# A change to a kernel

A Trainium2 kernel in raw Bass. Each change is traced through the code before it is run; then its result is given, and at the end why.

## The inputs

From the reference program:

~~~python
D_MODEL = 2048
BATCH = 1
SEQ = 256
DEPTH = 2
CHUNK = 64
EPS = 1e-6
A_BLOCK = 128
A_GROUPS = 4
A_WIDTH = D_MODEL // 2
A_GROUP_DIM = A_WIDTH // A_GROUPS
B_WINDOWS = (2, 4, 8, 16)
B_GROUPS = len(B_WINDOWS)
B_WIDTH = D_MODEL // 2
B_GROUP_DIM = B_WIDTH // B_GROUPS
EVEN_IN = 2 * A_WIDTH + B_WIDTH
EVEN_MIX = A_WIDTH + B_WIDTH
C_HEADS = 16
C_HEAD_DIM = 128
C_WIDTH = C_HEADS * C_HEAD_DIM
Q_BLOCK = 128
ODD_IN = 3 * C_WIDTH + C_HEADS
D_FF = 5632
CONV_WIDTH = 3
N_EVEN = (DEPTH + 1) // 2
N_ODD = DEPTH // 2
kernel_name = 'hybrid_gmlp_pool_fox_encoder'
_drawn_inputs = setup_inputs
def setup_inputs(seed: int = 0) -> dict:
    key = jax.random.key(seed)
    ks = jax.random.split(key, 20)
    f32 = jnp.float32
    def nrm(k, shape, scale):
        return jax.random.normal(k, shape, f32) * scale
    return {
        'x': nrm(ks[0], (BATCH, SEQ, D_MODEL), 1.0),
        'norm_mix_g': 1.0 + nrm(ks[1], (DEPTH, D_MODEL), 0.05),
        'norm_ffn_g': 1.0 + nrm(ks[2], (DEPTH, D_MODEL), 0.05),
        'final_norm_g': 1.0 + nrm(ks[3], (D_MODEL,), 0.05),
        'w_in_even': nrm(ks[4], (N_EVEN, D_MODEL, EVEN_IN), D_MODEL ** -0.5),
        'ln_v_g': 1.0 + nrm(ks[5], (N_EVEN, A_GROUPS, A_GROUP_DIM), 0.05),
        'ln_v_b': nrm(ks[6], (N_EVEN, A_GROUPS, A_GROUP_DIM), 0.02),
        'w_spatial': nrm(ks[7], (N_EVEN, A_GROUPS, A_BLOCK, A_BLOCK), A_BLOCK ** -0.5),
        'b_spatial': 1.0 + nrm(ks[8], (N_EVEN, A_GROUPS, A_BLOCK), 0.1),
        'w_pool': nrm(ks[9], (N_EVEN, B_GROUPS, B_GROUP_DIM, B_GROUP_DIM), B_GROUP_DIM ** -0.5),
        'pool_scale': 1.0 + nrm(ks[10], (N_EVEN, B_WIDTH), 0.1),
        'w_out_even': nrm(ks[11], (N_EVEN, EVEN_MIX, D_MODEL), EVEN_MIX ** -0.5),
        'w_in_odd': nrm(ks[12], (N_ODD, D_MODEL, ODD_IN), D_MODEL ** -0.5),
        'b_forget': jax.random.uniform(ks[13], (N_ODD, C_HEADS), f32, 1.0, 5.0),
        'w_out_odd': nrm(ks[14], (N_ODD, C_WIDTH, D_MODEL), C_WIDTH ** -0.5),
        'w_up': nrm(ks[15], (DEPTH, D_MODEL, 2 * D_FF), D_MODEL ** -0.5),
        'conv_w': nrm(ks[16], (DEPTH, CONV_WIDTH, 2 * D_FF), CONV_WIDTH ** -0.5),
        'conv_b': nrm(ks[17], (DEPTH, 2 * D_FF), 0.02),
        'w_down': nrm(ks[18], (DEPTH, D_FF, D_MODEL), D_FF ** -0.5),
    }
def setup_inputs(seed=0):
    import zlib
    import numpy as np
    out = dict(_drawn_inputs(seed))
    spreads = {}
    factors = {'ln_v_g': 3.074, 'ln_v_b': 7.312, 'conv_b': 3.409}
    for name, (base, spread) in spreads.items():
        noise = np.random.default_rng([zlib.crc32(name.encode()), seed]).standard_normal(out[name].shape)
        drawn = base * np.exp(spread * noise) if base else spread * noise
        out[name] = __import__('jax').numpy.asarray(drawn.astype(out[name].dtype))
    for name, factor in factors.items():
        out[name] = (out[name] * factor).astype(out[name].dtype)
    return out
~~~

## The kernel

This version passes the check below. Parts that the changes do not touch are left out, as marked.

~~~python
from contextlib import ExitStack
import concourse.bass as bass
from concourse import mybir
ALU = mybir.AluOpType
ACT = mybir.ActivationFunctionType
F32 = mybir.dt.float32
F32R = mybir.dt.float32r
AX_X = mybir.AxisListType.X
P = 128
RING = 4
LEAD = 3
PIECE = 2048
KC = 16
TOK = 256
# ... lines 15 to 20 left out
def build(nc, x_in, norm_mix_g, norm_ffn_g, final_norm_g, w_in_even, ln_v_g, ln_v_b, w_spatial,
          b_spatial, w_pool, pool_scale, w_out_even, w_in_odd, b_forget, w_out_odd, w_up, conv_w,
          conv_b, w_down, out, c_dram):
    D = x_in.shape[2]
    FF = w_down.shape[1]
    HEADS = b_forget.shape[1]
    FT = FF // P
    GROUP = 4
    NG = FT // GROUP
    AW = D // 2
    AG = ln_v_g.shape[1]
    GD = AW // AG
    assert (D, FF, GD, HEADS) == (2048, 5632, 256, 16) and x_in.shape[1] == TOK
# ... lines 34 to 40 left out
    N_MIX1 = N_FFN[0] + 12 * NG
    N_OUT1 = N_MIX1 + 48
    N_END = N_FFN[1] + 12 * NG
# ... lines 44 to 48 left out
    Q_FFN = [12, 12 + 4 * NG + 16]
    Q_MIX1 = 12 + 4 * NG
    A_OUT0, A_FFN, A_OUT1 = 0, [4, 4 + 4 * NG + 4], 4 + 4 * NG
# ... lines 52 to 54 left out
    X_READY = [0, A_OUT0, A_FFN[0] + 4 * (NG - 1), A_OUT1, A_FFN[1] + 4 * (NG - 1)]
    Q_READY = [0, Q_FFN[0], Q_MIX1, Q_FFN[1], Q_FFN[1] + 4 * NG]
# ... lines 57 to 63 left out
    with ExitStack() as ctx:
        def sb(name, shape, dt=F32):
            return ctx.enter_context(nc.sbuf_tensor(name, shape, dt))
        def sem(name):
            return ctx.enter_context(nc.semaphore(name))
        psT = ctx.enter_context(nc.psum_tensor("ps_turned", [P, 4, 512], F32))
        psA = ctx.enter_context(nc.psum_tensor("ps_straight", [P, 4, 512], F32))
        x = sb("x", [P, 2, D])
        H = sb("h_split", [P, KC, 2 * TOK], F32R)
        Y = sb("y_split", [P, KC, 2 * TOK], F32R)
        raw = sb("w_raw", [P, RING, PIECE])
        wh = sb("w_high", [P, RING, PIECE], F32R)
        wl = sb("w_low", [P, RING, PIECE], F32R)
# ... lines 77 to 81 left out
        rstdT = sb("rstd_rows", [P, TOK])
        small = sb("small", [P, 160])
        causal = sb("causal", [P, P])
        work = sb("work", [P, 5760])
        ssq = small[:, 0:8].rearrange("p (t n) -> p t n", t=2)
        ms, sd, rr, nt = (small[:, 8 + 2 * i:10 + 2 * i] for i in range(4))
        rstd = small[:, 16:18]
        vsum, vmu, vsq, vvar, vsd, vrr, vnt = (small[:, 24 + 8 * i:32 + 8 * i] for i in range(7))
        rmax, nmax, rsum, rinv = (small[:, 80 + 2 * i:82 + 2 * i] for i in range(4))
        cq = small[:, 88:152].rearrange("p (t h) -> p t h", t=2)
        w_row = small[:, 88:92]
        inv_count = small[:, 120:136]
        spare = work[:, 3584:4096].rearrange("p (m t) -> p m t", m=2)
# ... lines 95 to 113 left out
        bias = work[:, 4096:4864].rearrange("p (h k) -> p h k", h=2)
        f_wl = work[0:HEADS, 2064:2320]
        fl = work[0:HEADS, 2320:2576]
        fe = work[0:HEADS, 2576:2832]
        f_xl = work[0:HEADS, 4864:5120]
        sums = work[0:32, 4480:4736]
        cneg = work[0:HEADS, 4096:4352]
        probs = work[:, 4864:5248]
        wf_raw = work[:, 4864:5120]
        q_rstdT = work[:, 5248:5504]
        final_g = work[:, 0:2048]
# ... lines 125 to 130 stand in the diff
        s_gains = sem("mixer_gains_landed")
        s_rows = sem("rows_landed")
        s_conv = sem("conv_rows_landed")
        s_sp = sem("spatial_landed")
        s_bs = sem("spatial_bias_landed")
        s_wf = sem("forget_weights_landed")
        s_fg = sem("final_gain_landed")
        s_high = sem("high_ready")
        s_x_a = sem("first_half_of_x_chunk0_landed")
        s_raw_a = sem("first_half_of_piece0_landed")
        s_high_a = sem("first_half_of_piece0_high")
        s_turn_a = sem("first_half_of_chunk0_turned")
        s_turned_a = sem("first_half_of_chunk0_h_ready")
        s_low = sem("low_ready")
# ... lines 145 to 159 left out
        s_added = sem("panel_added")
        s_xadd = sem("x_added")
# ... lines 162 to 195 left out
        s_qk = sem("qk_ready")
        s_sc = sem("scores_done")
        s_scr = sem("scores_read")
        s_mx = sem("row_max_ready")
        s_exp = sem("exp_done")
        s_pr = sem("probs_ready")
        s_inv = sem("row_sums_inverted")
        s_ptc = sem("probs_turned")
        s_att = sem("att_done")
        s_atthi = sem("att_high")
# ... lines 206 to 213 stand in the diff
        s_fin1 = sem("scalar_part_ready")
        s_out = sem("out_stored")
        s_vc = sem("vector_chain")
        s_ac = sem("scalar_chain")
        def quad(w, q, c):
            return w[:, 4 * q:4 * q + 4, 512 * c:512 * c + 512]
        def half(w, k, c):
            return w[:, 8 * k:8 * k + 8, c:c + 256]
        def turned_bank(s, n, kk):
            if s in (1, 3) or (s, n) in ((0, 3), (2, 3)):
                return xT[n if s else 0][:, kk, :]
            return psT[:, 2 * (n % 2) + kk // 2, TOK * (kk % 2):TOK * (kk % 2) + TOK]
        block = ctx.enter_context(nc.Block())
        @block.sync
        def _(sp):
            def load(c, src, r=0):
                if not (isinstance(r, int) and c < RING):
                    sp.wait_ge(s_low, at(c - RING + 1, 12, r))
                kk = src.shape[1]
                sp.dma_start(raw[:, c % RING, :].rearrange("p (k n) -> p k n", k=kk), src)\
                    .then_inc(s_raw[c % RING], 16)
            piece0 = raw[:, 0, :].rearrange("p (k n) -> p k n", k=4)
            src = quad(W_IN0, 0, 2)
            sp.dma_start(x[:, :, 0:256], X_IN[:, :, 0:256]).then_inc(s_x_a, 16)
            sp.dma_start(x[:, :, 256:512], X_IN[:, :, 256:512]).then_inc(s_x[0], 16)
# ... lines 239 to 268 left out
            def load_ffn(l):
# ... lines 270 to 282 left out
                with sp.Fori(0, NG - 2) as r:
# ... lines 284 to 286 left out
                panels(B + 116, NG - 1, 0)
                panels(B + 120, NG - 1, 1)
                down(B + 124, NG - 2)
                down(B + 128, NG - 1)
            load_ffn(0)
            def load_heads(r):
                first = N_MIX1 - 12
                col = value(sp, at(2 * D - 512, 512, r))
                for q in range(4):
                    load(first + q, W_IN1[:, 4 * q:4 * q + 4, bass.ds(col, 512)], r)
                for pair in range(2):
                    for j in range(2):
                        col = value(sp, at(256 * pair + D * j - 512, 512, r))
                        for k in range(2):
                            load(first + 4 + 4 * pair + 2 * j + k, W_IN1[:, 8 * k:8 * k + 8, bass.ds(col, 256)], r)
            for n, (j, k) in enumerate(MIX1_FIRST):
                load(N_MIX1 + n, quad(W_IN1, k, 8) if j == "v" else half(W_IN1, k, 256 * (j // 2) + D * (j % 2)))
# ... lines 304 to 308 left out
            for t in range(2):
                for h, (c0, c1) in enumerate(OUT_PARTS):
                    sp.wait_ge(s_fin0, len(OUT_PARTS) * t + h + 1)
                    sp.dma_start(OUT[:, t, c0:c1], scaled[:, t, c0:c1]).then_inc(s_out, 16)
            sp.wait_ge(s_out, 2 * 16 * (len(OUT_PARTS) + 1))
        @block.gpsimd
        def _(pool):
# ... lines 316 to 331 left out
            diagonal = bias.rearrange("p h (b k) -> p h b k", b=3)[:, :, 0:3:2, :]
            def bias_tile(m, r=0):
# ... lines 334 to 336 left out
                pool.dma_start(bias[:, :, 0:P], heads[:, 0:P].unsqueeze(0).to_broadcast([P, 2, P]))\
                    .then_inc(s_bl, 16)
                pool.dma_start(bias[:, :, P:3 * P], heads.unsqueeze(0).to_broadcast([P, 2, TOK])).then_inc(s_bl, 16)
                pool.wait_ge(s_bl, at(32 * (m + 1), 32, r))
                for h in range(2):
                    ins = pool.tensor_tensor(diagonal[:, h], diagonal[:, h], causal[:, :].unsqueeze(1).to_broadcast([P, 2, P]), ALU.add)
# ... lines 343 to 347 left out
        def _(a):
            def fenced(ins, s, count):
                ins.then_inc(s, 1)
                a.wait_ge(s, count)
            chain = [0]
            def link(ins):
                chain[0] += 1
                fenced(ins, s_ac, chain[0])
            def high(c, r=0):
# ... lines 357 to 359 left out
                a.wait_ge(s_raw[s], at(16 * (c // RING + 1), 16 * 12 // RING, r))
                if not (isinstance(r, int) and c < RING):
                    a.wait_ge(s_used, at(c - RING + 1, 12, r))
                a.activation(wh[:, s, :], raw[:, s, :], ACT.Copy).then_inc(s_high, 1)
            def copy_low_half(q, slot, c, r=0, bank=None):
                if c is not None:
                    a.wait_ge(s_used, at(c + 1, 12, r))
                if not (isinstance(r, int) and q == 0):
                    a.wait_ge(s_added, at(q, 4, r))
                src = psT[:, 2 * slot:2 * slot + 2, TOK:] if bank is None else psA[:, bank:bank + 2, TOK:]
                fenced(a.activation(spare, src, ACT.Copy), s_spare, at(q + 1, 4, r))
            def squares(s, n):
# ... lines 372 to 375 left out
                else:
                    a.wait_ge(s_xadd, X_READY[s] + n + 1)
                    if n == 0:
                        a.wait_ge(s_added, Q_READY[s])
                for t in range(2):
                    ins = a.activation(spare.rearrange("p m t -> p (m t)"), x[:, t, 512 * n:512 * n + 512], ACT.Square,
                                       accum_out=ssq[:, t, n:n + 1])
# ... lines 383 to 407 left out
            a.activation(wh[:, 0, PIECE // 2:], raw[:, 0, PIECE // 2:], ACT.Copy).then_inc(s_high, 1)
# ... lines 409 to 412 left out
            def gelu_v(c):
# ... lines 414 to 416 left out
                for t in range(2):
                    for g in range(2):
                        i = 4 * t + 2 * c + g
                        ins = a.activation(z[:, t, 512 * c + GD * g:512 * c + GD * g + GD],
                                           psA[:, 2 * c + t, GD * g:GD * g + GD], ACT.Gelu,
                                           scale=rstd[:, t:t + 1], accum_out=vsum[:, i:i + 1])
                fenced(ins, s_z, c + 1)
            def z_squares(t):
                a.wait_ge(s_mu, 1)
                for g in range(AG):
                    i = 4 * t + g
                    ins = a.activation(pb[:, 0, 0:GD], z[:, t, GD * g:GD * g + GD], ACT.Square,
                                       bias=vmu[:, i:i + 1], accum_out=vsq[:, i:i + 1])
# ... lines 430 to 435 left out
            def yb_high(j):
                a.wait_ge(s_added, Q_WPOOL + j + 1)
# ... lines 438 to 489 left out
            def scale_last_tap(l, j, g, r=0):
# ... lines 491 to 494 left out
                for m in range(2):
                    i = at(2 * (j // 2) + m + 4 * g + FT * (j % 2), 4, r)
                    ins = a.activation(cc[j % 2][:, m, :], up[:, m, 2:], ACT.Identity,
                                       scale=taps[:, l, 2, bass.ds(i, 1)], bias=taps[:, l, 3, bass.ds(i, 1)])
# ... lines 499 to 509 left out
            def ffn(l):
# ... lines 511 to 546 left out
                c, g = B + 116, NG - 1
                for k in range(16):
# ... lines 549 to 555 left out
                    if l == 0 and k == 2:
                        a.wait_ge(s_yalo, 4)
                        a.dma_start(wf_raw.rearrange("p (k h) -> p k h", k=KC), W_IN1[:, :, 3 * D:3 * D + HEADS])\
                            .then_inc(s_wf, 16)
                        a.dma_start(bf, b_forget.rearrange("o h -> h o"), allow_slow_non_contiguous=True).then_inc(s_wf, 16)
                    if l == 0 and k == 10:
                        a.wait_ge(s_wf, 32)
                        twice = wf_raw.rearrange("p (k h) -> p k h", k=KC).unsqueeze(2).to_broadcast([P, KC, 2, HEADS])
                        fenced(a.activation(wf_split[:, :, 0:2 * HEADS].rearrange("p k (i h) -> p k i h", i=2), twice,
                                            ACT.Copy), s_wfs, 1)
# ... lines 566 to 575 left out
                    if k == 10 and l == 1:
                        a.wait_ge(s_actlo, 4 * NG)
                        a.dma_start(final_g, final_norm_g.unsqueeze(0).to_broadcast([P, D])).then_inc(s_fg, 16)
                    if l == 1 and k == 12:
                        link(a.activation(vsd, vvar, ACT.Sqrt))
# ... lines 581 to 583 left out
            def head_exp(hh, r=0):
                a.wait_ge(s_mx, at(hh + 1, 4, r))
                a.activation(probs[:, 0:P], probs[:, 0:P], ACT.Exp, bias=nmax[:, 0:1], accum_out=rsum[:, 0:1])
                fenced(a.activation(probs[:, P:3 * P], probs[:, P:3 * P], ACT.Exp, bias=nmax[:, 1:2],
                                    accum_out=rsum[:, 1:2]), s_exp, at(hh + 1, 4, r))
            def head_scale(hh, r=0):
                a.wait_ge(s_inv, at(hh + 1, 4, r))
                a.activation(probs[:, 0:P], probs[:, 0:P], ACT.Copy, scale=rinv[:, 0:1])
                fenced(a.activation(probs[:, P:3 * P], probs[:, P:3 * P], ACT.Copy, scale=rinv[:, 1:2]), s_pr,
                       at(hh + 1, 4, r))
            def head_high(hh, bank, r=0):
                a.wait_ge(s_att, at(hh + 1, 4, r))
                fenced(a.activation(Y[:, bass.ds(at(hh, 4, r), 1), 0:TOK].rearrange("p a t -> p (a t)"), bank[:, 0:TOK],
                                    ACT.Copy), s_atthi, at(hh + 1, 4, r))
            def heads_of_group(first, r=0):
                c = N_MIX1 + 12 * first
                for k in range(12):
# ... lines 601 to 608 left out
                    if first == 0 and k == 5:
                        a.wait_ge(s_f, 1)
                        a.activation(f_xl, psA[0:HEADS, 2, TOK:], ACT.Copy).then_inc(s_fT, 1)
                        fenced(a.activation(f_wl, psA[2 * HEADS:3 * HEADS, 2, 0:TOK], ACT.Copy), s_fT, 2)
                        a.wait_ge(s_fl, 1)
                        link(a.activation(fe, fe, ACT.Exp))
                        fenced(a.activation(fe, fe, ACT.Ln, bias=1.0), s_fe, 1)
                    if first and k in (0, 2, 4, 6):
                        head_high(hh - 4 + k // 2, psA[:, 3, :], r)
                    high(c + k + LEAD, r)
                    if k == 7:
# ... lines 620 to 624 left out
                        for t in range(2):
                            ins = a.activation(v[:, t, :], psA[:, t, :], ACT.Copy, scale=rstd[:, t:t + 1])
# ... lines 627 to 638 left out
                heads_of_group(1, r)
            for k in range(16):
                if k in (0, 2, 4, 6):
                    head_high(12 + k // 2, {0: psA[:, 3, :], 2: psT[:, 1, :]}.get(k, psT[:, 3, :]))
                if k in (10, 12, 15):
                    turned_high(3, {10: 0, 12: 1, 15: 2}[k])
                high(N_OUT1 + k + LEAD)
                if k in (1, 3):
                    head_exp(14 + k // 2)
                    head_scale(14 + k // 2)
# ... lines 649 to 654 stand in the diff
                fenced(a.activation(spare.rearrange("p m t -> p (m t)"), x[:, t, 512 * n:512 * n + 512], ACT.Square,
# ... lines 656 to 662 stand in the diff
                fenced(a.activation(scaled[:, t, 1408:D], scaled[:, t, 1408:D], ACT.Copy, scale=rstd[:, t:t + 1]),
# ... lines 664 to 675 stand in the diff
        def _(ve):
            def fenced(ins, s, count):
                ins.then_inc(s, 1)
                ve.wait_ge(s, count)
            chain = {"n": 0, "r": 0, "step": 0}
            def link(ins):
                chain["n"] += 1
                fenced(ins, s_vc, at(chain["n"], chain["step"], chain["r"]))
            def low(c, r=0):
                if isinstance(r, int) and c >= N_END:
                    return
                s = c % RING
                ve.wait_ge(s_high, at(c + 1, 12, r))
                if not (isinstance(r, int) and c < RING):
                    ve.wait_ge(s_used, at(c - RING + 1, 12, r))
                ve.tensor_tensor(wl[:, s, :], raw[:, s, :], wh[:, s, :].bitcast(F32), ALU.subtract).then_inc(s_low, 1)
            def add_halves(to, q, slot, r=0, bank=None):
                ve.wait_ge(s_spare, at(q + 1, 4, r))
                src = psT[:, 2 * slot:2 * slot + 2, 0:TOK] if bank is None else psA[:, bank:bank + 2, 0:TOK]
                fenced(ve.tensor_tensor(to, src, spare, ALU.add), s_added, at(q + 1, 4, r))
            def per_token(ap, factor):
                return ve.tensor_tensor(ap, ap, factor.unsqueeze(1).to_broadcast([P, 2, TOK]), ALU.mult)
            def split_low(y, src, high_done, count, signal):
                ve.wait_ge(high_done, count)
                fenced(ve.tensor_tensor(Y[:, y:y + 2, TOK:], src, Y[:, y:y + 2, 0:TOK].bitcast(F32), ALU.subtract),
                       signal, count)
            def turned_low(s, n):
                for kk in range(4):
# ... lines 704 to 706 left out
                    ins = ve.scalar_tensor_tensor(
                        out=H[:, k, TOK:], in0=turned_bank(s, n, kk),
                        scalar=cols[:, GAIN[s] + k:GAIN[s] + k + 1], in1=H[:, k, 0:TOK].bitcast(F32),
                        op0=ALU.mult, op1=ALU.subtract)
                    if s == 0 and n == 0 and kk == 1:
                        ins.then_inc(s_turned_a, 1)
                        ve.wait_ge(s_raw_a, 16)
                        fenced(ve.tensor_copy(wh[:, 0, 0:PIECE // 2], raw[:, 0, 0:PIECE // 2]), s_high_a, 1)
# ... lines 715 to 726 left out
            def add_to_x(i, n, c, r=0, sums=None):
                ve.wait_ge(s_used, at(c + 1, 12, r))
                for t in range(2):
                    xc = x[:, t, 512 * n:512 * n + 512]
                    ins = ve.tensor_tensor(xc, xc, psA[:, 2 * (i % 2) + t, :] if sums is None else sums[:, t, :], ALU.add)
                fenced(ins, s_xadd, at(i + 1, 4, r))
            def mean_square(s):
                ve.wait_ge(s_sq, 4 * s + 4)
                link(ve.tensor_reduce(ms, ssq, AX_X, ALU.add))
                fenced(ve.tensor_scalar(ms, ms, 1.0 / D, EPS, ALU.mult, ALU.add), s_ms, s + 1)
            def refined_rsqrt(out_, var, root_, y, t, last=None, count=1):
                link(ve.reciprocal(y, root_))
                link(ve.tensor_tensor(t, y, y, ALU.mult))
                link(ve.tensor_tensor(t, t, var, ALU.mult))
                link(ve.tensor_scalar(t, t, -0.5, 1.5, ALU.mult, ALU.add))
                ins = ve.tensor_tensor(out_, y, t, ALU.mult)
# ... lines 743 to 746 left out
            def rstd_columns(s):
                ve.wait_ge(s_sd, s + 1)
                refined_rsqrt(rstd, ms, sd, rr, nt, last=s_rstd, count=s + 1)
# ... lines 750 to 758 left out
            fenced(ve.tensor_copy(cols[:, 0:32], psA[:, 2, 0:32]), s_cols, 1)
# ... lines 760 to 764 left out
            def spatial_weights():
                for l in range(2):
                    ve.wait_ge(s_vec, l + 2)
                    if l == 0:
                        link(ve.tensor_copy(cols[:, 32:88], psT[:, 2, 8 * FT + 32:8 * FT + 88]))
                    link(ve.tensor_copy(taps[:, l, :, :], psT[:, 2 + l, 0:4 * 2 * FT].rearrange("p (j m) -> p j m", j=4)))
                ve.wait_ge(s_spT, 1)
                link(ve.tensor_copy(WT, psT[:, 0, :].rearrange("p (g t) -> p g t", g=AG)))
                fenced(ve.memset(WT[64:P, :, 0:64], 0.0), s_WT, 1)
                ve.tensor_reduce(w_row[0:64, :], w_sp[0:64, :, 0:64], AX_X, ALU.add)
                link(ve.tensor_reduce(w_row[64:P, :], w_sp[64:P, :, :], AX_X, ALU.add))
            ve.wait_ge(s_const, 4)
            def pool_windows(j):
# ... lines 778 to 783 left out
                for i in range(j + 1):
                    sh, dst = 1 << i, bufs[i % 2]
                    lo = 2 * sh if i < j else 16
                    link(ve.tensor_tensor(dst[:, :, lo:], src[:, :, lo:], src[:, :, lo - sh:272 - sh], ALU.add))
# ... lines 788 to 909 left out
            def ffn(l):
# ... lines 911 to 955 left out
                for k in range(16):
# ... lines 957 to 978 left out
                    if k >= 8 and not (l == 1 and k >= 12):
                        add_to_x(A_FFN[l] + 4 * (NG - 2) + k - 8, k % 4, c + k)
# ... lines 981 to 986 left out
            def head_logits(hh, bank, r=0):
                ve.wait_ge(s_sc, at(hh + 1, 4, r))
                ve.wait_ge(s_bias, at(hh // 2 + 1, 2, r))
                for t in range(2):
                    a0, a1 = (0, P) if t == 0 else (P, 3 * P)
                    ins = ve.scalar_tensor_tensor(out=probs[:, a0:a1], in0=bank[:, a0:a1],
                                                  scalar=cq[:, t, bass.ds(at(hh, 4, r), 1)], in1=bias[:, hh % 2, a0:a1],
                                                  op0=ALU.add, op1=ALU.add)
                fenced(ins, s_scr, at(hh + 1, 4, r))
                ve.tensor_reduce(rmax[:, 0:1], probs[:, 0:P], AX_X, ALU.max)
                link(ve.tensor_reduce(rmax[:, 1:2], probs[:, P:3 * P], AX_X, ALU.max))
                fenced(ve.tensor_scalar(nmax, rmax, -1.0, None, ALU.mult), s_mx, at(hh + 1, 4, r))
# ... lines 999 to 1011 left out
            def head_low(hh, bank, r=0):
                ve.wait_ge(s_atthi, at(hh + 1, 4, r))
                y = bass.ds(at(hh, 4, r), 1)
                fenced(ve.tensor_tensor(Y[:, y, TOK:].rearrange("p a t -> p (a t)"), bank[:, 0:TOK],
                                        Y[:, y, 0:TOK].rearrange("p a t -> p (a t)").bitcast(F32), ALU.subtract),
                       s_attlo, at(hh + 1, 4, r))
            def heads_of_group(first, r=0):
                c, hh = N_MIX1 + 12 * first, 4 * first
                for k in range(12):
# ... lines 1021 to 1031 left out
                    if first and k in (0, 2, 4, 6):
                        head_low(hh - 4 + k // 2, psA[:, 3, :], r)
# ... lines 1034 to 1036 left out
                    if h is not None:
                        head_logits(h, psA[:, 2, :], r)
                    if first == 0 and k == 5:
                        ve.wait_ge(s_fT, 2)
                        link(ve.tensor_tensor(fl, psA[0:HEADS, 2, 0:TOK], f_xl, ALU.add))
                        link(ve.tensor_tensor(fl, fl, f_wl, ALU.add))
                        link(ve.tensor_tensor(fl, fl, rstdT[0:HEADS, :], ALU.mult))
                        link(ve.tensor_scalar(fl, fl, bf, None, ALU.add))
                        fenced(ve.scalar_tensor_tensor(out=fe, in0=fl, scalar=-1.0, in1=fl, op0=ALU.mult, op1=ALU.min),
# ... lines 1046 to 1048 left out
                        link(ve.tensor_tensor_scan(sums[0:HEADS, :], fl, fe, 0.0, ALU.add, ALU.subtract))
# ... lines 1050 to 1052 left out
                        fenced(ve.tensor_scalar(cneg, sums[0:HEADS, :], -1.0, None, ALU.mult), s_cq, 1)
# ... lines 1054 to 1056 left out
                    if first == 0 and k == 2:
                        spread_rstd()
                        link(ve.tensor_scalar(q_rstdT, rstdT[:, :], float(P) ** -0.5, None, ALU.mult))
# ... lines 1060 to 1068 left out
            for k in range(16):
                if k in (0, 2, 4):
                    head_blocks(13 + k // 2)
                if k in (0, 2, 4, 6):
                    head_low(12 + k // 2, {0: psA[:, 3, :], 2: psT[:, 1, :]}.get(k, psT[:, 3, :]))
                if k in (1, 3):
                    head_logits(14 + k // 2, psT[:, 2, :])
# ... lines 1076 to 1080 left out
                if k in (7, 8, 11, 15):
                    c = {7: 0, 8: 1, 11: 2, 15: 3}[k]
                    add_to_x(A_OUT1 + c, c, N_OUT1 + k, sums=psT if c == 2 else None)
                if k in (7, 8, 9, 10, 12, 13):
                    c = {7: 0, 8: 0, 9: 1, 10: 1, 12: 2, 13: 2}[k]
                    turn_blocks(3, c, (0, 1) if k in (7, 9, 12) else (2, 3))
            ffn(1)
            def last_add(t, n):
                i = 4 * t + n
                ve.wait_ge(s_last, i + 1)
                xc = x[:, t, 512 * n:512 * n + 512]
                fenced(ve.tensor_tensor(xc, xc, (psT if t else psA)[:, n, :], ALU.add), s_xlast, i + 1)
                if i == 0:
                    ve.wait_ge(s_fg, 16)
# ... lines 1095 to 1108 stand in the diff
                link(ve.tensor_scalar(u, u, -0.5, 1.5, ALU.mult, ALU.add))
                fenced(ve.tensor_tensor(rstd[:, t:t + 1], y, u, ALU.mult), s_final, t + 1)
                for c0, c1 in OUT_PARTS:
                    chunk = scaled[:, t, c0:c1]
                    ve.tensor_scalar(chunk, chunk, rstd[:, t:t + 1], None, ALU.mult).then_inc(s_fin0, 1)
# ... lines 1114 to 1126 stand in the diff
            def turned_half(c, k, slot, acts, r=0, ps=psT):
                s = c % RING
                hi = wh[:, s, :].rearrange("p (k n) -> p k n", k=8)
                lo = wl[:, s, :].rearrange("p (k n) -> p k n", k=8)
                if k == 0:
                    pe.wait_ge(s_high, at(c + 1, 12, r))
                    wide_products(hi, k, slot, acts, False, ps)
                    pe.wait_ge(s_low, at(c + 1, 12, r))
                    ins = narrow_products(lo, k, slot, acts, False, ps)
                else:
                    pe.wait_ge(s_low, at(c + 1, 12, r))
                    narrow_products(lo, k, slot, acts, False, ps)
                    ins = wide_products(hi, k, slot, acts, False, ps)
                ins.then_inc(s_used, 1)
            def wide_products(hi, k, slot, acts, narrow_ran, ps=psT):
                for m in range(2):
                    for kk in range(8):
                        K = 8 * k + kk
                        ins = pe.matmul(ps[:, 2 * slot + m, :], hi[:, kk, P * m:P * m + P], acts[:, K, :],
                                        start=(K == 0 and not narrow_ran), stop=(K == KC - 1), skip_group_check=True)
                return ins
            def narrow_products(lo, k, slot, acts, opens, ps=psT):
                for m in range(2):
                    for kk in range(8):
                        K = 8 * k + kk
                        ins = pe.matmul(ps[:, 2 * slot + m, TOK:], lo[:, kk, P * m:P * m + P], acts[:, K, 0:TOK],
                                        start=(K == 0 and opens), stop=(K == KC - 1), skip_group_check=True)
                return ins
            def turned_panel(c, j, acts, r=0):
                slot = j % 2
                hi = [wh[:, (c + k) % RING, :].rearrange("p (k n) -> p k n", k=8) for k in range(2)]
                lo = [wl[:, (c + k) % RING, :].rearrange("p (k n) -> p k n", k=8) for k in range(2)]
                if j % 2 == 0:
                    for k in range(2):
                        pe.wait_ge(s_high, at(c + k + 1, 12, r))
                        wide_products(hi[k], k, slot, acts, False)
                    for k in range(2):
                        pe.wait_ge(s_low, at(c + k + 1, 12, r))
                        narrow_products(lo[k], k, slot, acts, False).then_inc(s_used, 1)
                else:
                    for k in range(2):
                        pe.wait_ge(s_low, at(c + k + 1, 12, r))
                        narrow_products(lo[k], k, slot, acts, True)
                    for k in range(2):
                        wide_products(hi[k], k, slot, acts, True).then_inc(s_used, 1)
            def straight_quad(c, slot, acts, k0, first, last, r=0, ps=psA):
                s = c % RING
                hi = wh[:, s, :].rearrange("p (k n) -> p k n", k=4)
                lo = wl[:, s, :].rearrange("p (k n) -> p k n", k=4)
                def product(t, kk, weights, al, begin, end):
                    a0 = P * t + (TOK if al else 0)
                    return pe.matmul(ps[:, 2 * slot + t, :], acts[:, k0 + kk, a0:a0 + P], weights[:, kk, :],
                                     start=begin, stop=end)
                pe.wait_ge(s_high, at(c + 1, 12, r))
                for t in range(2):
                    for kk in range(4):
                        product(t, kk, hi, False, first and kk == 0, False)
                        product(t, kk, hi, True, False, False)
                pe.wait_ge(s_low, at(c + 1, 12, r))
                for t in range(2):
                    for kk in range(4):
                        ins = product(t, kk, lo, False, False, last and kk == 3)
                ins.then_inc(s_used, 1)
            def transpose_x(s, n):
                if n < 2:
                    if s:
                        pe.wait_ge(s_added, Q_READY[s])
                else:
                    pe.wait_ge(s_turned, 4 * s + n - 1)
                if s:
                    pe.wait_ge(s_xadd, X_READY[s] + n + 1)
# ... lines 1198 to 1207 left out
            def warm(count):
                for _ in range(count):
                    pe.matmul(psA[:, 3, 0:P], ident[:, :], ones[:, :], start=True, stop=True)
            def first_quad():
                hi = wh[:, 0, :].rearrange("p (k n) -> p k n", k=4)
                lo = wl[:, 0, :].rearrange("p (k n) -> p k n", k=4)
                for kk in range(4):
# ... lines 1215 to 1217 left out
                    if kk == 2:
                        pe.wait_ge(s_turned, 1)
                        pe.wait_ge(s_high, 1)
                    for t in range(2):
                        for al in (0, TOK):
                            pe.matmul(psA[:, t, :], H[:, kk, al + P * t:al + P * t + P], hi[:, kk, :],
                                      start=(kk == 0 and al == 0), stop=False)
                pe.wait_ge(s_low, 1)
                for t in range(2):
                    for kk in range(4):
                        ins = pe.matmul(psA[:, t, :], H[:, kk, P * t:P * t + P], lo[:, kk, :], start=False, stop=False)
# ... lines 1229 to 1232 left out
            pe.transpose(psA[:, 2, 0:32], rows[0:32, :], ident[0:32, 0:32]).then_inc(s_vec, 1)
            transpose_x(0, 0)
            warm(5)
            for q in range(4):
                for c in range(2):
# ... lines 1238 to 1246 left out
                    if n == 4:
                        pe.wait_ge(s_rows, 16 * 4)
                        pe.transpose(psT[:, 2, 8 * FT:8 * FT + 88], rows, ident[0:88, 0:88])
                        pe.wait_ge(s_conv, 16 * 4)
                        for l in range(2):
                            for j in range(4):
                                ins = pe.transpose(psT[:, 2 + l, 2 * FT * j:2 * FT * j + 2 * FT], conv_rows[:, l, j, :],
# ... lines 1254 to 1256 left out
                        for g in range(AG):
                            ins = pe.transpose(psT[:, 0, P * g:P * g + P], w_sp[:, g, :], ident[:, :])
                        ins.then_inc(s_spT, 1)
            pe.wait_ge(s_WT, 1)
            for j in range(4):
                for k in range(2):
                    if j >= 2 and k == 0:
                        pe.wait_ge(s_added, Q_POOL + j - 1)
                    turned_half(N_POOL + 2 * j + k, k, j % 2, H)
            def pool_product(g):
                s = N_WPOOL % RING
                hi = wh[:, s, :].rearrange("p (k n) -> p k n", k=8)
                lo = wl[:, s, :].rearrange("p (k n) -> p k n", k=8)
                if g == 0:
                    pe.wait_ge(s_low, N_WPOOL + 1)
                    pe.wait_ge(s_z, 2)
                if g >= 2:
                    pe.wait_ge(s_added, Q_WPOOL + g - 1)
                pe.wait_ge(s_plo, g + 1)
                for m in range(2):
                    bank = psA[:, 2 * (g % 2) + m, :]
                    for kk in range(2):
                        K = 2 * g + kk
                        pe.matmul(bank, hi[:, K, P * m:P * m + P], Y[:, K, :], start=(kk == 0), stop=False,
                                  skip_group_check=True)
                        ins = pe.matmul(bank[:, TOK:], lo[:, K, P * m:P * m + P], Y[:, K, 0:TOK], start=False,
                                        stop=(kk == 1), skip_group_check=True)
                ins.then_inc(s_wp if g < 3 else s_used, 1)
            for j in range(4):
                for k in range(2):
# ... lines 1287 to 1289 left out
                    if k == 0:
                        pe.wait_ge(s_added, [Q_POOL + 3, Q_POOL + 4, Q_U[0] + 1, Q_U[1] + 1][j])
                    turned_half(N_U[j][k], k, j % 2, H)
                if j == 1:
                    pe.wait_ge(s_zn, 1)
                    pe.wait_ge(s_added, Q_WPOOL + 4)
                    for g in range(AG):
                        for m in range(2):
                            for b in range(2):
                                c0 = TOK * m + P * b
                                ins = pe.matmul(psA[:, g, c0:c0 + P], z[:, b, GD * g + P * m:GD * g + P * m + P],
                                                WT[:, g, :], start=(c0 == 0), stop=True, skip_group_check=True)
                    ins.then_inc(s_gate, 1)
            for n, (c, q) in enumerate(OUT0_ORDER):
                if n in (0, 4):
                    pe.wait_ge(s_ya, 2 + n // 2)
                if c >= 2 and n % 4 == 0:
                    pe.wait_ge(s_xadd, A_OUT0 + c - 1)
                if c == 0:
                    pe.wait_ge(s_yblo if q >= 2 else s_yalo, 2 * (q % 2) + 2)
                straight_quad(N_OUT0 + n, c % 2, Y, 4 * q, n % 4 == 0, n % 4 == 3)
            def panel(l, g, j, c, r=0):
                q = Q_FFN[l] + 4 * g + j
                if g or j >= 2 or not isinstance(r, int):
                    pe.wait_ge(s_added, at(q - 1, 4, r))
                turned_panel(c, j, H, r)
            def down(l, g, c, r=0, frm=0, transposes=False):
                if frm:
                    pe.wait_ge(s_actlo, 22 * l + 2 * g + 2)
                else:
                    pe.wait_ge(s_actlo, at(22 * l + 2 * g + 2, 2, r))
                for n in range(4):
                    i = A_FFN[l] + 4 * g + n
                    pe.wait_ge(s_xadd, at(i - 1, 4, r))
                    straight_quad(c + n, n % 2, Y, 4 * frm, True, True, r)
                    if transposes and n >= 1:
                        transpose_x(2, n - 1)
# ... lines 1327 to 1350 stand in the diff
                    pe.wait_ge(s_turned, 4 * s + 2 + 2 * k)
                    for j in range(4):
                        if k == 0:
                            pe.wait_ge(s_xadd, X_READY[s] + max(j + 1, 3))
                        turned_half(B + 4 * k + j, k, j % 2, H, ps=psA if j >= 2 else psT)
                with pe.Fori(0, NG - 2) as r:
                    panel(l, 1, 0, B + 8, r)
                    panel(l, 1, 1, B + 10, r)
                    down(l, 0, B + 12, r)
                    panel(l, 1, 2, B + 16, r)
                    panel(l, 1, 3, B + 18, r)
                for j in range(4):
                    panel(l, NG - 1, j, B + 116 + 2 * j)
                down(l, NG - 2, B + 124)
                if l == 0:
                    down(l, NG - 1, B + 128, frm=1, transposes=True)
# ... lines 1367 to 1369 left out
            def scores(hh, bank, group, r=0):
# ... lines 1371 to 1378 left out
                pe.matmul(bank[:, 0:P], qT[:, m, 0:P], kT[:, m, 0:P], start=True, stop=True, skip_group_check=True)
                pe.matmul(bank[:, P:3 * P], qT[:, m, P:TOK], kT[:, m, :], start=False, stop=True,
                          skip_group_check=True).then_inc(s_sc, 1)
            def attend(hh, bank, group, r=0):
# ... lines 1383 to 1387 left out
                pe.matmul(bank[:, 0:TOK], v[:, 0, f:f + P], probsT[:, 0:TOK], start=True, stop=False,
                          skip_group_check=True)
                pe.matmul(bank[:, P:TOK], v[:, 1, f:f + P], probsT[:, TOK:3 * P], start=False, stop=True,
                          skip_group_check=True).then_inc(s_att, 1)
            def forget_sums():
                pe.wait_ge(s_wfs, 2)
                pe.wait_ge(s_turned, 12)
                for k in range(KC):
                    ins = pe.matmul(psA[0:3 * HEADS, 2, :], wf_split[:, k, :], H[:, k, :], start=(k == 0),
                                    stop=(k == KC - 1))
                ins.then_inc(s_f, 1)
            SB, AB = psA[:, 2, :], psA[:, 3, :]
            def heads_of_group(first, r=0):
                c, hh = N_MIX1 + 12 * first, 4 * first
                for k in range(12):
                    if first == 0:
                        j, part = MIX1_FIRST[k]
                        pe.wait_ge(s_turned, 9 + min(k, 2) if k < 4 else 12)
                        if k == 0:
                            pe.wait_ge(s_xadd, A_FFN[0] + 4 * NG - 1)
                        if k == 4:
                            forget_sums()
                        if j == "v":
                            straight_quad(c + k, 0, H, 4 * part, part == 0, part == 3)
                        else:
                            if j >= 2 and part == 0:
                                pe.wait_ge(s_added, Q_MIX1 + j - 1)
                            turned_half(c + k, part, j % 2, H)
# ... lines 1416 to 1419 left out
                    else:
                        j = (k - 4) // 2
                        if k % 2 == 0:
                            pe.wait_ge(s_added, at(Q_MIX1 + 4 * first + j - 1, 4, r))
# ... lines 1424 to 1435 left out
            for n, (c, q) in enumerate(OUT1_ORDER):
# ... lines 1437 to 1441 left out
                if c == 3 and q == 0:
                    pe.wait_ge(s_xadd, A_OUT1 + 2)
                pe.wait_ge(s_attlo, 14 if n == 6 else 4 * q + 4)
                straight_quad(N_OUT1 + n, 0 if c == 2 else c % 2, Y, 4 * q, q == 0, q == 3, ps=psT if c == 2 else psA)
                if n in (0, 2):
                    scores(14 + n // 2, psT[:, 2, :], 3)
                if n in (1, 3, 5):
                    attend(13 + n // 2, psT[:, 1 if n == 1 else 3, :], 3)
# ... lines 1450 to 1468 left out
~~~

## The check

Each version is built for the chip and then run in the instruction-level simulator with its race detector on. The run must end, and the outputs must be finite and agree with the reference within bounds. A version can fail by a data race, a semaphore race, a deadlock, NaN or inf, wrong values, a read of memory that it has not written, or a refusal by the build. The simulator fills memory that was never written with NaN and refuses most reads of bytes that still belong to an earlier tile. The race detector takes semaphore waits and drains, with what follows from them, as order. Queue order serves between TensorE's matmuls and transposes, except in the row-tile case below; on another engine it does not order a compute instruction's write after an earlier compute instruction's read, whatever the distance. It also counts as data races, when nothing orders them, two engines on one PSUM bank and 32-partition quadrant, reads included; two matmuls from different row tiles of one tiling mode into one bank and quadrant; and two Pool instructions in which different Q7 cores both read or both write the same 16 partitions, the cores being counted from each operand's start partition. A wait on an engine's compute instruction covers its earlier compute instructions. Most reads of SBUF or PSUM bytes last written under another tensor's name are refused, padding included.

## Change 1, to the kernel above

~~~diff
--- before.py
+++ after.py
@@ -125,6 +125,7 @@
         xT = [work[:, c0:c0 + 1024].rearrange("p (k t) -> p k t", k=4) for c0 in (0, 1024, 2048, 4096)]
         scaled = raw[:, 0:2, :]
         part = small[:, 152:154]
+        last_half = small[:, 154:155]
         OUT_PARTS = [(0, 256), (256, 768), (768, 1408)]
         s_raw = [sem(f"raw_landed{i}") for i in range(RING)]
         s_x = [sem(f"x_landed{i}") for i in range(4)]
@@ -206,8 +207,10 @@
         s_attlo = sem("att_low")
         s_last = sem("last_sums_done")
         s_xlast = sem("last_sums_added")
+        s_begun = sem("second_token_tile_put_in_psum")
+        s_scaled = sem("second_token_tile_times_gain")
         s_sqlast = sem("last_squares_summed")
-        s_part = sem("first_three_mean_squares_ready")
+        s_part = sem("early_mean_squares_ready")
         s_sdlast = sem("final_root_ready")
         s_final = sem("final_rstd_ready")
         s_fin0 = sem("vector_part_ready")
@@ -649,6 +652,15 @@
                 if k in (8, 9, 12):
                     squares(3, {8: 0, 9: 1, 12: 2}[k])
             ffn(1)
+            def begin_sums(n):
+                a.wait_ge(s_xadd, A_FFN[1] + 4 * (NG - 2) + n + 1)
+                if n == 0:
+                    a.wait_ge(s_added, Q_FFN[1] + 4 * NG)
+                a.activation(psT[:, n, :], x[:, 1, 512 * n:512 * n + 512], ACT.Copy).then_inc(s_begun, 1)
+            def square_of_sums(i, n, c0, c1, total):
+                a.wait_ge(s_last, i + 1)
+                fenced(a.activation(spare.rearrange("p m t -> p (m t)")[:, 0:c1 - c0], psT[:, n, c0:c1], ACT.Square,
+                                    accum_out=total), s_sqlast, i + 1)
             def last_square(t, n):
                 i = 4 * t + n
                 a.wait_ge(s_xlast, i + 1)
@@ -656,7 +668,8 @@
                                     accum_out=ssq[:, t, n:n + 1]), s_sqlast, i + 1)
             def last_root(t):
                 a.wait_ge(s_part, t + 1)
-                fenced(a.activation(sd[:, t:t + 1], ssq[:, t, 3:4], ACT.Sqrt, bias=part[:, t:t + 1], scale=1.0 / D),
+                fenced(a.activation(sd[:, t:t + 1], last_half if t else ssq[:, t, 3:4], ACT.Sqrt, bias=part[:, t:t + 1],
+                                    scale=1.0 / D),
                        s_sdlast, t + 1)
             def finish(t):
                 a.wait_ge(s_final, t + 1)
@@ -664,12 +677,16 @@
                        s_fin1, t + 1)
                 a.dma_start(OUT[:, t, 1408:D], scaled[:, t, 1408:D]).then_inc(s_out, 16)
             for n in range(4):
+                begin_sums(n)
+            for n in range(4):
                 last_square(0, n)
             last_root(0)
-            last_square(1, 0)
+            square_of_sums(4, 0, 0, 512, ssq[:, 1, 0:1])
             finish(0)
-            for n in range(1, 4):
-                last_square(1, n)
+            for n in range(1, 3):
+                square_of_sums(4 + n, n, 0, 512, ssq[:, 1, n:n + 1])
+            square_of_sums(7, 3, 0, 256, ssq[:, 1, 3:4])
+            square_of_sums(8, 3, 256, 512, last_half)
             last_root(1)
             finish(1)
         @block.vector
@@ -1095,14 +1112,19 @@
                 ins = ve.tensor_tensor(scaled[:, t, 512 * n:512 * n + 512], xc, final_g[:, 512 * n:512 * n + 512], ALU.mult)
                 if n == 3:
                     link(ins)
-            def three_mean_squares(t):
-                ve.wait_ge(s_sqlast, 4 * t + 3)
-                link(ve.tensor_reduce(part[:, t:t + 1], ssq[:, t, 0:3], AX_X, ALU.add))
+            def gain_times_sums(i, n, c0, c1):
+                ve.wait_ge(s_last, i + 1)
+                fenced(ve.tensor_tensor(scaled[:, 1, 512 * n + c0:512 * n + c1], psT[:, n, c0:c1],
+                                        final_g[:, 512 * n + c0:512 * n + c1], ALU.mult), s_scaled, i - 3)
+            def early_mean_squares(t):
+                early = 4 * t + 3 + t
+                ve.wait_ge(s_sqlast, early)
+                link(ve.tensor_reduce(part[:, t:t + 1], ssq[:, t, 0:3 + t], AX_X, ALU.add))
                 fenced(ve.tensor_scalar(part[:, t:t + 1], part[:, t:t + 1], 1.0 / D, EPS, ALU.mult, ALU.add), s_part, t + 1)
             def finish(t):
                 y, m, u = rr[:, t:t + 1], ms[:, t:t + 1], nt[:, t:t + 1]
-                ve.wait_ge(s_sqlast, 4 * t + 4)
-                link(ve.tensor_scalar(m, ssq[:, t, 3:4], 1.0 / D, part[:, t:t + 1], ALU.mult, ALU.add))
+                ve.wait_ge(s_sqlast, 4 + 5 * t)
+                link(ve.tensor_scalar(m, last_half if t else ssq[:, t, 3:4], 1.0 / D, part[:, t:t + 1], ALU.mult, ALU.add))
                 ve.wait_ge(s_sdlast, t + 1)
                 link(ve.reciprocal(y, sd[:, t:t + 1]))
                 link(ve.scalar_tensor_tensor(out=u, in0=y, scalar=m, in1=y, op0=ALU.mult, op1=ALU.mult))
@@ -1114,13 +1136,14 @@
             for n in range(4):
                 last_add(0, n)
                 if n == 3:
-                    three_mean_squares(0)
-            last_add(1, 0)
+                    early_mean_squares(0)
+            gain_times_sums(4, 0, 0, 512)
             finish(0)
-            for n in range(1, 4):
-                if n == 3:
-                    three_mean_squares(1)
-                last_add(1, n)
+            for n in range(1, 3):
+                gain_times_sums(4 + n, n, 0, 512)
+            gain_times_sums(7, 3, 0, 256)
+            early_mean_squares(1)
+            gain_times_sums(8, 3, 256, 512)
             finish(1)
         @block.tensor
         def _(pe):
@@ -1327,24 +1350,34 @@
             def last_down(c):
                 pe.wait_ge(s_actlo, 4 * NG)
                 pe.wait_ge(s_added, Q_FFN[1] + 4 * NG)
-                for t in range(2):
-                    for n in range(4):
-                        if t == 0 and n % 2 == 0:
-                            pe.wait_ge(s_xadd, A_FFN[1] + 4 * (NG - 2) + 3 + n // 2)
-                        bank, s = (psT if t else psA)[:, n, :], (c + n) % RING
-                        hi = wh[:, s, :].rearrange("p (k n) -> p k n", k=4)
-                        lo = wl[:, s, :].rearrange("p (k n) -> p k n", k=4)
-                        if t == 0:
-                            pe.wait_ge(s_high, c + n + 1)
-                        for kk in range(4):
-                            a0 = P * t
-                            pe.matmul(bank, Y[:, 4 + kk, a0:a0 + P], hi[:, kk, :], start=(kk == 0), stop=False)
-                            pe.matmul(bank, Y[:, 4 + kk, TOK + a0:TOK + a0 + P], hi[:, kk, :], start=False, stop=False)
-                        if t == 0:
-                            pe.wait_ge(s_low, c + n + 1)
-                        for kk in range(4):
-                            ins = pe.matmul(bank, Y[:, 4 + kk, P * t:P * t + P], lo[:, kk, :], start=False, stop=(kk == 3))
-                        ins.then_inc(s_last, 1)
+                for n in range(4):
+                    if n % 2 == 0:
+                        pe.wait_ge(s_xadd, A_FFN[1] + 4 * (NG - 2) + 3 + n // 2)
+                    bank, s = psA[:, n, :], (c + n) % RING
+                    hi = wh[:, s, :].rearrange("p (k n) -> p k n", k=4)
+                    lo = wl[:, s, :].rearrange("p (k n) -> p k n", k=4)
+                    pe.wait_ge(s_high, c + n + 1)
+                    for kk in range(4):
+                        pe.matmul(bank, Y[:, 4 + kk, 0:P], hi[:, kk, :], start=(kk == 0), stop=False)
+                        pe.matmul(bank, Y[:, 4 + kk, TOK:TOK + P], hi[:, kk, :], start=False, stop=False)
+                    pe.wait_ge(s_low, c + n + 1)
+                    for kk in range(4):
+                        ins = pe.matmul(bank, Y[:, 4 + kk, 0:P], lo[:, kk, :], start=False, stop=(kk == 3))
+                    ins.then_inc(s_last, 1)
+                for n, c0, c1 in ((0, 0, 512), (1, 0, 512), (2, 0, 512), (3, 0, 256), (3, 256, 512)):
+                    bank, s = psT[:, n, c0:c1], (c + n) % RING
+                    hi = wh[:, s, :].rearrange("p (k n) -> p k n", k=4)
+                    lo = wl[:, s, :].rearrange("p (k n) -> p k n", k=4)
+                    pe.wait_ge(s_begun, n + 1)
+                    for kk in range(4):
+                        pe.matmul(bank, Y[:, 4 + kk, P:TOK], hi[:, kk, c0:c1], start=False, stop=False,
+                                  skip_group_check=True)
+                        pe.matmul(bank, Y[:, 4 + kk, TOK + P:2 * TOK], hi[:, kk, c0:c1], start=False, stop=False,
+                                  skip_group_check=True)
+                    for kk in range(4):
+                        ins = pe.matmul(bank, Y[:, 4 + kk, P:TOK], lo[:, kk, c0:c1], start=False, stop=(kk == 3),
+                                        skip_group_check=True)
+                    ins.then_inc(s_last, 1)
             def ffn(l):
                 B, s = N_FFN[l], 1 + 2 * l
                 for k in range(2):
~~~

### Trace

1. The hunks, in order.
 - Vector/scalar names: `last_half = small[:, 154:155]`, one fp32 column in SBUF.
 - Semaphores `s_begun` and `s_scaled` are added; `s_part` is only relabelled.
 - ScalarE helpers: `begin_sums(n)` copies x, token tile 1, chunk n, into `psT[:, n, :]`. `square_of_sums` reads `psT[:, n, c0:c1]`, writes `spare` and an accumulator column, and increments `s_sqlast`.
 - ScalarE `last_root(1)` takes `last_half` in place of `ssq[:, 1, 3:4]`.
 - ScalarE tail: four `begin_sums`, then squares numbered i = 4..8 for token tile 1.
 - VectorE: `gain_times_sums` reads `psT[:, n, c0:c1]`, writes `scaled[:, 1, ...]` and increments `s_scaled`. `early_mean_squares` and `finish` get new counts.
 - VectorE tail: five `gain_times_sums` replace `last_add(1, n)`.
 - TensorE `last_down`: tile 0 goes into psA as before. Tile 1 goes into psT with `start=False` throughout, and bank 3 is done in two halves.

2. Names and space. `small` is 160 columns wide, `part` takes 152:154 and `cq` ends at 152, so column 154 overlaps no printed view. `last_half` is written first by `square_of_sums(8, 3, 256, 512, last_half)` through `accum_out`, under the tensor `small`. Its readers are `last_root(1)`, later on the same engine after a fenced instruction, and `finish(1)` on VectorE after `ve.wait_ge(s_sqlast, 9)`. That closes it.

3. Seeding PSUM from ScalarE: does a `start=False` matmul add to the copy or overwrite it? The Trainium skill's PSUM page says ScalarE writes do not change the written bits, and that a matmul without the first flag adds where the bit is set. So the bits must be set in all 512 columns of psT banks 0 to 3.
 The last printed TensorE users of psT for l=1 are `panel(l, NG - 1, j, ...)`, j = 0..3, with slot j % 2, covering banks 0..3. The final writers are j = 2 (banks 0, 1) and j = 3 (banks 2, 3).
 For j = 2, `wide_products` starts with `start=True` at K = 0 and writes 512 columns. For j = 3, narrow products open with `start=True` on columns 256:512, which clears the bank's bits and sets those columns; wide products then run with `start=False` over all 512, setting the rest. `down(l, NG - 2, B + 124)` uses psA. All bits are set, so the sums come out as x plus product.

4. Is the seed ordered after earlier users of psT? NG = 5632/128/4 = 11 and A_FFN[1] = 4 + 44 + 4 = 52. `begin_sums(0)` waits `s_xadd` for 52 + 36 + 1 = 89. The vector loop calls `add_to_x(A_FFN[l] + 4 * (NG - 2) + k - 8, ...)` with i = 88 at k = 8, which raises `s_xadd` to 89; n = 3 waits 92, and i = 91 gives it. So chunk n of x is final for the tile's earlier groups.
 For PSUM, `a.wait_ge(s_added, Q_FFN[1] + 4 * NG)` follows the VectorE read of the last panel, which itself follows the panel's matmuls. ScalarE's own reads in `copy_low_half` are fenced. The seed is ordered.

5. Seed against product: TensorE waits `pe.wait_ge(s_begun, n + 1)` before bank n, and `begin_sums(n)` increments it on the ACTIVATE. ScalarE may be writing bank n+1 while TensorE writes bank n; the banks differ. This closes.

6. Counts. `s_last` gets 4 from tile 0, then 5, 6, 7, 8, 9. `s_sqlast` gets 1..4 from `last_square(0, n)` and 5..9 from `square_of_sums(i)` with i = 4..8. `early_mean_squares(1)` waits 4 + 3 + 1 = 8, covering `ssq[:, 1, 0:4]`; `finish(1)` waits 9. `s_scaled` gets i - 3 = 1..5, matching five calls.
 Cycles: VectorE `finish(0)` needs `s_sdlast` 1, which ScalarE's `last_root(0)` gives before any wait on `s_final`. ScalarE's `finish(0)` needs `s_final` 1, which VectorE reaches after gain(4), whose own wait is `s_last` 5. VectorE at `early_mean_squares(1)` needs ScalarE's square 7, which needs `s_last` 8 only. TensorE waits on neither. No deadlock.

7. Now psT bank 0 after `s_last` reaches 5. ScalarE: `a.wait_ge(s_last, i + 1)` with i = 4, then ACTIVATE reads `psT[:, 0, 0:512]`. VectorE: `ve.wait_ge(s_last, i + 1)` with i = 4, then `tensor_tensor` reads `psT[:, 0, 0:512]`. Is one ordered behind the other? The only semaphore that VectorE's read raises is `s_scaled`, and the only wait on it in the diff is inside VectorE's own `fenced`. ScalarE's read raises `s_sqlast` to 5; VectorE's next wait on it before the read is not 5: gain(4) follows `early_mean_squares(0)`, which waits 3.
 In the other direction, ScalarE enters square 4 after `last_root(0)`, which needs `s_part` 1, raised before gain(4). That orders neither read. So two engines read all four quadrants of one bank with nothing between them. The check counts this as a data race, reads included, and the Trainium skill's PSUM page says ScalarE-read with VectorE-read on one bank and quadrant raises a collision.

8. The same pair repeats: i = 5 on bank 1 and i = 6 on bank 2 each wait only on `s_last` 6 and 7. For i = 7, both read bank 3 columns 0:256 after `s_last` 8.

9. Bank 3's halves. TensorE's fifth pass writes `psT[:, 3, 256:512]` after `s_begun` 4, already met in the fourth pass, and no wait on `s_sqlast` or `s_scaled` stands between. Meanwhile both readers take columns 0:256 of the same bank after `s_last` 8. Disjoint columns do not help, because a collision goes by bank and quadrant. This is a second unordered conflict, a TensorE write against two reads.

10. Remaining places. `scaled[:, 1, ...]` is fenced on `s_scaled` before VectorE's final scaling. ScalarE's scaling of columns 1408:D waits `s_final` 2, later still. `final_g` was awaited with `s_fg` in `last_add(0, 0)`. VectorE's only PSUM input is the sum; the gain is in SBUF, so the operand is legal. `spare` is reused under fenced instructions. None of these fails.

11. Weighing: the values would be right and the counts close, so neither wrong values nor a hang is expected. The unordered ScalarE and VectorE reads of psT bank 0 come first and hold on every schedule for a detector that works from waits; the bank 3 write against reads follows. The forecast is a data race by PSUM bank conflict.

Verdict before the run: it fails with a data race (chance of passing: 4 in 100).

### Result

The version failed with a data race.

~~~text
PsumBankConflict: PSUM bank conflict (core 0): Activation READ(ps_turned) and the earlier DVE READ(ps_turned) both use PSUM bank 0, partitions 0-31, and nothing orders them: the earlier instruction is DVE instruction #2031 and engine Activation is only synchronized with DVE instructions through #2030.
Prior Instruction I-4900 : DVE TensorTensor wait:S[last_sums_done]>=5 out=[dt.float32@w_raw_set+2048:[[8192, 128], [1, 512]]] in=[dt.float32@ps_turned_set:[[2048, 128], [1, 512]], dt.float32@work_set:[[5760, 128], [1, 512]]] op=AluOpType.mult  update:S[second_token_tile_times_gain]++1
Current Instruction I-2397 : ACT Activation wait:S[last_sums_done]>=5 out=[dt.float32@work_set+3584:[[5760, 128], [1, 512]], dt.float32@small_set+4:[[160, 128], [1, 1]]] in=[dt.float32@ps_turned_set:[[2048, 128], [1, 512]], 0, 1, 0] func=ActivationFunctionType.Square  update:S[last_squares_summed]++1
~~~

## Trying a fix

Step 7 found it: DVE #2031 is `gain_times_sums(4, ...)`, I-2397 is `square_of_sums(4, ...)`, both released by `last_sums_done` 5 on bank 0. Steps 8 and 9 add banks 1 to 3 and the half-bank write. ScalarE must follow VectorE, and TensorE's last half both.

~~~diff
--- before.py
+++ after.py
@@ -659,5 +659,5 @@
                 a.activation(psT[:, n, :], x[:, 1, 512 * n:512 * n + 512], ACT.Copy).then_inc(s_begun, 1)
             def square_of_sums(i, n, c0, c1, total):
-                a.wait_ge(s_last, i + 1)
+                a.wait_ge(s_scaled, i - 3)
                 fenced(a.activation(spare.rearrange("p m t -> p (m t)")[:, 0:c1 - c0], psT[:, n, c0:c1], ACT.Square,
                                     accum_out=total), s_sqlast, i + 1)
@@ -1370,4 +1370,6 @@
                     lo = wl[:, s, :].rearrange("p (k n) -> p k n", k=4)
                     pe.wait_ge(s_begun, n + 1)
+                    if c0:
+                        pe.wait_ge(s_sqlast, 8)
                     for kk in range(4):
                         pe.matmul(bank, Y[:, 4 + kk, P:TOK], hi[:, kk, c0:c1], start=False, stop=False,
~~~

Each square now follows its product through `s_scaled` 1 to 5, and the product follows TensorE through `s_last`. Only the last half has `c0` nonzero; `s_sqlast` 8 covers both reads of 0:256. No cycle appears: square 7 needs product 7 and `s_last` 8, neither needing the last half. The remaining risk is a fault hidden behind this one, chiefly the written bits under the copied seed, which step 3 found set. A pass is likely. Chance of passing: 88 in 100.

The patched version passed the check.

The pass shows in simulation that with both orders in place no conflict is reported and that the added waits do not deadlock; the patched version was not run on a chip. The patch cures the fault. It gives up the overlap of ScalarE's squares with VectorE's products on one bank, and of TensorE's last half with the reads of columns 0:256. That "ScalarE must follow VectorE" is too strict: by the code each product could instead wait on `s_sqlast` for its square. Another mend for the halves, by the code, is to put the seed and the sums of the last half in `psA` bank 0, free after `s_xlast` 1. No run tested either hunk alone.

## Why change 1 failed

The rule that decides is the check's, and the PSUM page's in the Trainium skill: two engines may not use one bank and quadrant unordered, reads included.

In the kernel before the change, `last_add(1, n)` alone read these sums from the bank, and ScalarE squared `x` after `s_xlast`.

A chip can fail here too where the two reads overlap in time: the PSUM page measured ScalarE-read with VectorE-read raising the collision error.

The trace in hindsight. Step 7 decided it, naming the bank, both readers and the missing order.

Step 6 has a false claim: square 7 "needs `s_last` 8 only". In ScalarE's order it also stands behind `finish(0)`, which waits `s_final` 1, and squares 5 and 6. VectorE raises `s_final` to 1 before `early_mean_squares(1)`, so there is still no cycle. Its "TensorE waits on neither" is loose too: `last_down` waits `s_begun`, which ScalarE raises, and `s_xadd`, which VectorE raises.

Step 9's second conflict holds by the code, but the message reports only the pair on bank 0. The patched version keeps both halves in bank 3 and orders them, so its pass does not show that conflict by itself. The pass does support in simulation the seeding argument of step 3.

To carry over. When a second engine begins to use a PSUM bank and quadrant that another engine uses, check that waits, direct or through a third engine, order one access after the other; a shared wait on the producer does not order two readers. When a bank's sums are split in halves, check the producer's write of one half against reads of the other.
